# Hybrid convolution and pooling block with gated feed-forward and embedding gate

A Trainium2 kernel in raw Bass, and a series of changes to it. Each change is traced through the code, then its result is given.

The kernel gives each engine its own instruction stream in one block and orders the streams with named semaphores. The Sync engine loads weights and activations, the Scalar engine copies them into rounded high parts and evacuates PSUM, and GpSimd subtracts the low parts and forms the pooling windows. The Vector engine normalises rows, subtracts low parts, applies the SiLU product and adds residuals. TensorE forms each `product` from three matmuls of high and low parts, leaving out low times low. Rows of `act_hi` and `act_lo` hold normalised activations first, then `pw_raw` in half of row 2, then the mixer's outputs.

## The inputs

The reference program's inputs, by name, type and shape:

~~~text
x: float32 [1, 1024, 1024]
p: float32 [1, 1, 1024, 256]
g_mix: float32 [1, 1024]
w_in: float32 [1, 1024, 1536]
conv_w: float32 [1, 31, 512]
conv_b: float32 [1, 512]
ln_g: float32 [1, 512]
ln_b: float32 [1, 512]
pool_w: float32 [1, 4, 128, 128]
pool_scale: float32 [1, 512]
w_out: float32 [1, 1024, 1024]
g_ffn: float32 [1, 1024]
w_gate_up: float32 [1, 1024, 5632]
w_down: float32 [1, 2816, 1024]
g_ple_gate: float32 [1, 1024]
w_ple_gate: float32 [1, 1024, 1024]
w_ple_up: float32 [1, 256, 1024]
g_ple_post: float32 [1, 1024]
g_final: float32 [1024]
~~~

## The kernel

This version passes the check below. Parts that the changes do not touch are left out, as marked.

~~~python
from contextlib import ExitStack
import numpy as np
import concourse.bass as bass
from concourse import mybir
F32, F32R, BF16 = mybir.dt.float32, mybir.dt.float32r, mybir.dt.bfloat16
ALU, ACT = mybir.AluOpType, mybir.ActivationFunctionType
P = 128
EPS = 1e-6
BANK = 512
HEADPAD = 16
DMA = 16
def hybrid_block(nc, x, p, g_mix, w_in, conv_w, conv_b, ln_g, ln_b, pool_w, pool_scale, w_out,
                 g_ffn, w_gate_up, w_down, g_ple_gate, w_ple_gate, w_ple_up, g_ple_post,
                 g_final, out):
    SEQ, D = x.shape[1], x.shape[2]
    C = conv_w.shape[2]
    TAPS = conv_w.shape[1]
    GROUPS = pool_w.shape[1]
    F = w_down.shape[1]
    DP = p.shape[3]
    TT = SEQ // P
    KD = D // P
    KC = C // P
    KP = DP // P
    HALVES = SEQ // BANK
    HT = TT // HALVES
    NCH = F // (2 * P)
    PAD = TAPS - 1
    UW = PAD + SEQ
# ... lines 30 to 40 left out
    e_dram = nc.dram_tensor("e_scratch", (TT, P, D), F32, kind="Internal").ap()
    with ExitStack() as ctx:
        def sb(name, shape, dt=F32):
            return ctx.enter_context(nc.sbuf_tensor(name, shape, dt))
        def sem(name):
            return ctx.enter_context(nc.semaphore(name))
# ... lines 47 to 76 left out
        ps = ctx.enter_context(nc.psum_tensor("ps", [P, 8, BANK], F32))
        def cols_of(w, m):
            piece = w[:, 2 * (m % 2):2 * (m % 2) + 2, :].rearrange("p a (b n) -> p (a b) n", n=2 * P)
            return piece[:, :, (m // 2) * P:(m // 2 + 1) * P]
        def pair(b):
            return ps[:, b:b + 2, :].rearrange("p a b -> p (a b)")
# ... lines 83 to 122 left out
        pooled_lo = sem("pooled_lo")
        pw_hi_ok = sem("pw_hi_ok")
        pw_lo_ok = sem("pw_lo_ok")
        p_turned = sem("p_turned")
        p_copied = sem("p_copied")
# ... lines 128 to 141 left out
        silu_ok = sem("silu_ok")
        mix_lo_ok = sem("mix_lo_ok")
        const_mm = sem("const_mm")
        const_ok = sem("const_ok")
        rows_done = sem("rows_done")
        rows_added = sem("rows_added")
        gu_mm = sem("gu_mm")
        sig_ok = sem("sig_ok")
        gs_ok = sem("gs_ok")
        in_ok = sem("in_ok")
        in_hi = sem("in_hi")
        in_lo = sem("in_lo")
        pg_hi = sem("pg_hi")
        pg_lo = sem("pg_lo")
        pg_mm = sem("pg_mm")
        gate_ok = sem("gate_ok")
        eg_ok = sem("eg_ok")
        ge_ok = sem("ge_ok")
        res_ok = sem("res_ok")
        fin_ok = sem("fin_ok")
        N_IN, N_PLE, N_WO = 12, KP, KD
        N_TABLES = 2 + sum(2 << g for g in range(GROUPS))
        GU0 = N_IN + N_PLE + N_WO
        S_B, S_PLE, S_V, S_WOQ, S_WOU = 4, 8, 10, 14, 18
        V_STRIPE, V_GROUP = (2, 0, 3, 1), (3, 2, 1, 0)
        AB = [(0, c) for c in range(KC)] + [(1, c) for c in (2, 3, 0, 1)]
        LN_BANK = (6, 7, 4, 5)
        Q_AFTER = (3, 6)
        WO_BANK = (0, 2, 6, 0, 2, 0, 2, 0)
        def turn_bank(norm, t):
            return (6 - 2 * (t % 2), 6, 0)[norm]
        def ab_at(c):
            return (ws_hi, ws_lo, 2 * c) if c < 2 else (bs_hi, bs_lo, 2 * (c - 2))
        def q_place(s):
            return (wide[:, 0, 0:SEQ], wide[:, 0, 0:SEQ], wide[:, 3, 0:SEQ], scr[:, 0, :])[s]
        def sigmoid_b(n):
            return wide[:, 3, HEADPAD + (n % 2) * BANK:HEADPAD + (n % 2 + 1) * BANK]
        def silu_place(n):
            return ((gain[:, :], scr[:, 2, :]), (scr[:, 0, :], scr[:, 1, :]))[n // KC][n % 2]
        def cols_stripe(w, m):
            return w[:, m, :].rearrange("p (k n) -> p k n", k=KD)
        block = ctx.enter_context(nc.Block())
        @block.sync
        def _(sp):
            def load_gain(g):
                sp.dma_start(gain[:, :], g.partition_broadcast(P)).then_inc(gain_in, DMA)
            def load_cols(view, lo, hi):
                for j, first in enumerate((lo, hi)):
                    sp.dma_start(raw[:, 2 * j:2 * j + 2, :].rearrange("p a (b n) -> p (a b) n", n=256),
                                 view[:, :, bass.ds(first, 256)]).then_inc(raw_in[j], DMA)
            def load_pair(half, signals):
                for j, first in enumerate((0, C)):
                    piece = raw[:, 2 * j:2 * j + 2, :].rearrange("p a (b n) -> p (a b) n", n=256)
                    sp.dma_start(piece[:, :, half * P:(half + 1) * P],
                                 w_in_v[:, :, first + half * P:first + (half + 1) * P]).then_inc(signals[j], DMA)
            def load_rows(j, rows):
                sp.dma_start(raw[:, 2 * j:2 * j + 2, :], rows).then_inc(raw_in[j], DMA)
            def load_x(t, dst):
                sp.dma_start(dst, x_v[t]).then_inc(x_in[t], DMA)
# ... lines 201 to 209 left out
            load_x(7, xres[:, 7, :])
            sp.dma_start(scr[0:TAPS, 2, 0:C], conv_w[0]).then_inc(const_in, DMA)
            for n, src in enumerate((conv_b, ln_g, ln_b, pool_scale)):
                sp.dma_start(scr[KC * n:KC * (n + 1), 2, C:C + P], src[0].rearrange("(c p) -> c p", p=P))\
                  .then_inc(const_in, DMA)
            sp.wait_ge(w_lo, S_B)
            load_cols(w_in_v, 256, C + 256)
            sp.dma_start(raw_b[:, :, :].rearrange("p a (t d) -> p (a t) d", d=DP), p_v).then_inc(rawb_in, DMA)
            sp.dma_start(pw_raw[:, :].rearrange("p (g d) -> p g d", g=GROUPS),
                         pool_w[0].rearrange("g c d -> c g d")).then_inc(pw_in, DMA)
            sp.wait_ge(w_lo, S_PLE)
# ... lines 221 to 256 left out
            for j in range(2):
                sp.dma_start(wide[:, 2 + j, 0:D], e_dram[j]).then_inc(e_in[j], DMA)
            sp.wait_ge(wd_lo, 2 * NCH)
            sp.dma_start(raw_b[:, 0, :], g_ple_post[0].partition_broadcast(P)).then_inc(gfin_in, DMA)
# ... lines 261 to 264 left out
            for t in range(TT):
                if t + 2 < TT:
                    sp.wait_ge(ge_ok, t + 1)
                    sp.dma_start(wide[:, 2 + t % 2, 0:D], e_dram[t + 2]).then_inc(e_in[t % 2], DMA)
                sp.wait_ge(fin_ok, t + 1)
                sp.dma_start(out_v[t], scr[:, t % 2, :]).then_inc(out_stored[t % 2], DMA)
            for j in range(2):
                sp.wait_ge(out_stored[j], DMA * (TT // 2))
        @block.gpsimd
        def _(pool):
            def rms(n, ready, ms_done, done, k):
                pool.wait_ge(ready, k)
                pool.tensor_scalar(ss[:, n:n + 1], ss[:, n:n + 1], 1.0 / D, EPS, ALU.mult, ALU.add)\
                    .then_inc(ms_done, 1)
                pool.wait_ge(ms_done, k)
                pool.tensor_tensor(rs[:, n:n + 1], ss[:, n:n + 1], neg_half[:, :], ALU.pow).then_inc(done, 1)
            def lo(dst, src, hi, done):
                pool.tensor_tensor(dst, src, hi.bitcast(F32), ALU.subtract).then_inc(done, 1)
            def split_cols(m, n, hi=ws_hi, lo_=ws_lo, at=None):
                pool.wait_ge(w_hi, n)
                at = m if at is None else at
                lo(cols_stripe(lo_, at), cols_of(raw, m), cols_stripe(hi, at), w_lo)
            def split_row(src, r, dst_hi, dst_lo, n):
                pool.wait_ge(w_hi, n)
                lo(dst_lo, src[:, r, :], dst_hi, w_lo)
            pool.memset(ident[:, :], 0.0).then_inc(ident_ok, 1)
            pool.memset(neg_half[:, :], -0.5).then_inc(tables_ok, 1)
            pool.wait_ge(ident_ok, 1)
            pool.affine_select(out=ident[:, :], in_=ident[:, :], compare_op=ALU.not_equal, fill=1.0,
                               base=0, pattern=[[-1, P]], channel_multiplier=1).then_inc(ident_ok, 1)
            pool.wait_ge(tables_ok, 1)
            def norm_1(t):
                rms(t, ss_ok, ms_ok, rs_ok, t + 1)
            norm_1(0)
            norm_1(1)
            norm_1(2)
            split_cols(0, 1)
            norm_1(3)
            split_cols(1, 2)
            norm_1(4)
            norm_1(5)
            norm_1(6)
            norm_1(7)
            split_cols(2, 3)
            split_cols(3, 4)
            pool.wait_ge(xn_ok, TT)
            pool.memset(u_all[:, :, 0:PAD], 0.0).then_inc(upad_ok, 1)
            for g in range(GROUPS):
                for n in range(2 << g):
                    pool.memset(head[:, g, n:n + 1], (2 << g) / (n + 1)).then_inc(tables_ok, 1)
            pool.memset(wide[:, :, 0:HEADPAD], 0.0).then_inc(tables_ok, 1)
            pool.wait_ge(tables_ok, N_TABLES)
            def gate_u(n):
                h, c = AB[n]
                pool.wait_ge(ab_ev, n + 1)
                u = u_all[:, c, PAD + h * BANK:PAD + (h + 1) * BANK]
                pool.tensor_tensor(u, u, sigmoid_b(n), ALU.mult).then_inc(u_ok, 1)
            def p_low(k):
                pool.wait_ge(p_copied, 2 * (k + 1))
                lo(bs_lo[:, k, :], scr[:, 2, :], bs_hi[:, k, :], p_lo_ok)
            gate_u(0)
            for m in range(2):
                split_cols(m, S_B + m + 1, bs_hi, bs_lo)
            gate_u(1)
            for m in range(2, 4):
                split_cols(m, S_B + m + 1, bs_hi, bs_lo)
            for n in (2, 3, 4):
                gate_u(n)
            p_low(0)
            gate_u(5)
            p_low(1)
            for r in range(KP):
                split_row(raw_b, r, bs_hi[:, 2 + r, :], bs_lo[:, 2 + r, :], S_PLE + r + 1)
            gate_u(6)
            for s in range(2):
                split_cols(V_STRIPE[s], S_V + s + 1, at=s)
            gate_u(7)
            for s in range(2, 4):
                split_cols(V_STRIPE[s], S_V + s + 1, at=s)
            steps = [0]
            def window(s):
                g = V_GROUP[s]
                src = wide[:, 3 * (s % 2), :]
                pool.wait_ge(v_ev, s + 1)
                for j in range(g + 1):
                    dst, sh = wide[:, 1 + j % 2, :], 1 << j
                    if j:
                        pool.wait_ge(win_step, steps[0])
                    steps[0] += 1
                    pool.tensor_tensor(dst[:, HEADPAD:], src[:, HEADPAD:],
                                       src[:, HEADPAD - sh:HEADPAD + SEQ - sh], ALU.add).then_inc(win_step, 1)
                    src = dst
                pool.wait_ge(win_step, steps[0])
                first = src[:, HEADPAD:HEADPAD + (2 << g)]
                pool.tensor_tensor(first, first, head[:, g, 0:2 << g], ALU.mult).then_inc(head_ok, 1)
                pool.wait_ge(head_ok, s + 1)
                pool.wait_ge(wv_ok, s + 1)
                pool.tensor_tensor(scr[:, s % 2, :], src[:, HEADPAD:], scr[:, s % 2, :], ALU.subtract)\
                    .then_inc(pooled_ok, 1)
                pool.wait_ge(pooled_ok, s + 1)
            def pooled_low(s):
                pool.wait_ge(pooled_hi, s + 1)
                lo(ws_lo[:, s, :], scr[:, s % 2, :], ws_hi[:, s, :], pooled_lo)
            def q_low(s):
                k = KC + V_GROUP[s]
                pool.wait_ge(q_copied, 2 * (s + 1))
                lo(act_lo[:, k, :], q_place(s), act_hi[:, k, :], q_lo_ok)
            def ln_rs(h):
                pool.wait_ge(var_ok, HT * (h + 1))
                for t in range(h * HT, (h + 1) * HT):
                    pool.tensor_tensor(lrs[:, t:t + 1], mv[:, t, 1:2], neg_half[:, :], ALU.pow).then_inc(lrs_ok, 1)
            def wo_q(j):
                split_row(raw, 3 - j, bs_hi[:, 3 - j, :], bs_lo[:, 3 - j, :], S_WOQ + j + 1)
            window(0)
            ln_rs(0)
            window(1)
            pooled_low(0)
            window(2)
            pool.wait_ge(pw_hi_ok, 1)
            lo(act_lo[:, 2, BANK:2 * BANK], pw_raw[:, :], act_hi[:, 2, BANK:2 * BANK], pw_lo_ok)
            pooled_low(1)
            window(3)
            q_low(0)
            pooled_low(2)
            q_low(1)
            pooled_low(3)
            wo_q(0)
            q_low(2)
            wo_q(1)
            q_low(3)
            wo_q(2)
            wo_q(3)
            for j, k in enumerate((2, 3, 0, 1)):
                split_row(raw, k, ws_hi[:, k, :], ws_lo[:, k, :], S_WOU + j + 1)
            e_cols = slice(4 * TT, 5 * TT)
            pool.wait_ge(e_sq, TT)
            pool.tensor_scalar(ss[:, e_cols], ss[:, e_cols], 1.0 / D, EPS, ALU.mult, ALU.add).then_inc(e_ms, 1)
            pool.wait_ge(e_ms, 1)
            for t in range(TT):
                n = 4 * TT + t
                pool.tensor_tensor(rs[:, n:n + 1], ss[:, n:n + 1], neg_half[:, :], ALU.pow).then_inc(e_rs, 1)
# ... lines 406 to 412 left out
            def ffn_splits(i, last):
                for f in range(2):
                    pool.wait_ge(wd_hi, i * 2 + (f + 1))
                    lo(bs_lo[:, f, :], raw_b[:, f, :], bs_hi[:, f, :], wd_lo)
                for m in range(4):
                    if last:
                        split_row(raw, m, ws_hi[:, m, :], ws_lo[:, m, :], GU0 + 4 * NCH + m + 1)
                    else:
                        split_cols(m, i * 4 + (GU0 + 4 + m + 1))
            with pool.Fori(0, NCH - 1) as i:
                ffn_splits(i, False)
            ffn_splits(NCH - 1, True)
            def times_post(t):
                pool.wait_ge(e_in[t % 2], DMA * (t // 2 + 1))
                if t == 0:
                    pool.wait_ge(gfin_in, 2 * DMA)
                e = wide[:, 2 + t % 2, 0:D]
                pool.tensor_tensor(e, e, raw_b[:, 0, :], ALU.mult).then_inc(eg_ok, 1)
            for t in range(TT):
                rms(2 * TT + t, ss_ok, ms_ok, rs_ok, 2 * TT + t + 1)
# ... lines 433 to 439 left out
        def _(act):
            def copy(dst, src, done, scale=1.0):
                act.activation(dst, src, ACT.Copy, scale=scale).then_inc(done, 1)
            def split_cols(m, raw_count, dst=ws_hi, at=None, signal=None):
                act.wait_ge((signal or raw_in)[m % 2], raw_count)
                copy(cols_stripe(dst, m if at is None else at), cols_of(raw, m), w_hi)
            def split_row(r, dst, raw_count):
                act.wait_ge(raw_in[r // 2], raw_count)
                copy(dst, raw[:, r, :], w_hi)
            def square(t, norm):
                n = norm * TT + t
                if n:
                    act.wait_ge(ss_ok, n)
                act.activation(junk[:, :], xres[:, t, :], ACT.Square, accum_out=ss[:, n:n + 1]).then_inc(ss_ok, 1)
            def turned_hi(t, norm):
                n = norm * TT + t
                for j in range(2):
                    act.wait_ge(turned, 2 * n + j + 1)
                    copy(act_hi[:, 4 * j:4 * j + 4, t * P:(t + 1) * P],
                         ps[:, turn_bank(norm, t) + j, :].rearrange("p (k s) -> p k s", k=4), act_hi_ok)
            def square_x(t):
                act.wait_ge(x_in[t], DMA)
                square(t, 0)
            def evac_ab(n):
                h, c = AB[n]
                b = 2 * (n % 2)
                act.wait_ge(ab_mm, n + 1)
                if n == 0:
                    act.wait_ge(upad_ok, 1)
                if n >= 2:
                    act.wait_ge(u_ok, n - 1)
                act.activation(u_all[:, c, PAD + h * BANK:PAD + (h + 1) * BANK], ps[:, b, :], ACT.Copy)
                act.activation(sigmoid_b(n), ps[:, b + 1, :], ACT.Sigmoid)\
                    .then_inc(ab_ev, 1)
            def copy_p(k):
                act.wait_ge(p_turned, k + 1)
                if k:
                    act.wait_ge(p_lo_ok, k)
                else:
                    act.wait_ge(const_mm, 1)
                act.activation(scr[:, 2, :], pair(6), ACT.Copy).then_inc(p_copied, 1)
                copy(bs_hi[:, k, :], pair(6), p_copied)
            square_x(0)
            square_x(1)
            turned_hi(0, 0)
            square_x(2)
            turned_hi(1, 0)
            square_x(3)
            turned_hi(2, 0)
            split_cols(0, DMA, signal=first_in)
            turned_hi(3, 0)
            split_cols(1, DMA, signal=first_in)
            square_x(4)
            square_x(5)
# ... lines 494 to 506 left out
                split_cols(m, 2 * DMA, bs_hi)
            for n in (2, 3, 4):
                evac_ab(n)
            copy_p(0)
            evac_ab(5)
            copy_p(1)
            act.wait_ge(rawb_in, 2 * DMA)
            for r in range(KP):
                copy(bs_hi[:, 2 + r, :], raw_b[:, r, :], w_hi)
            evac_ab(6)
            act.wait_ge(ab_mm, 7)
            for s in range(2):
                split_cols(V_STRIPE[s], 3 * DMA, at=s)
            evac_ab(7)
            for s in range(2, 4):
                split_cols(V_STRIPE[s], 3 * DMA, at=s)
            def evac_v(s):
                act.wait_ge(v_mm, s + 1)
                if s >= 2:
                    act.wait_ge(pooled_ok, s - 1)
                else:
                    act.wait_ge(u_ok, 2 * KC)
                copy(wide[:, 3 * (s % 2), HEADPAD:], pair(2 * (s % 2)), v_ev)
            def window_v(s):
                act.wait_ge(v_ev, s + 1)
                if s >= 2:
                    act.wait_ge(pooled_lo, s - 1)
                copy(scr[:, s % 2, :], wide[:, 3 * (s % 2), HEADPAD:], wv_ok, scale=float(2 << V_GROUP[s]))
            def pooled_high(s):
                act.wait_ge(pooled_ok, s + 1)
                act.wait_ge(v_mm, s + 1)
                copy(ws_hi[:, s, :], scr[:, s % 2, :], pooled_hi)
            def scale_shift(n):
                h, c = divmod(n, KC)
                y = silu_place(n)
                b = LN_BANK[c] if h else 6 + c % 2
                act.wait_ge(lnb_mm, n + 1)
                if n >= 2:
                    act.wait_ge(mix_lo_ok, n - 1)
                act.activation(y[:, 0:BANK], ps[:, b, :], ACT.Identity, bias=lnb[:, c:c + 1], scale=lng[:, c:c + 1])
                act.activation(y[:, BANK:2 * BANK], ps[:, b, :], ACT.Sigmoid, bias=lnb[:, c:c + 1],
                               scale=lng[:, c:c + 1]).then_inc(y_ok, 1)
            def evac_e(t):
                act.wait_ge(e_mm, t + 1)
                if t:
                    act.wait_ge(e_sq, t)
                act.activation(junk[:, :], pair(2 * (t % 2)), ACT.Square,
                               accum_out=ss[:, 4 * TT + t:4 * TT + t + 1]).then_inc(e_sq, 1)
                if t >= 2:
                    act.wait_ge(e_stored[t % 2], DMA * (t // 2))
                copy(raw_b[:, t % 2, :], pair(2 * (t % 2)), e_ok)
            def evac_q(s):
                g = V_GROUP[s]
                act.wait_ge(q_mm, s + 1)
                if s == 1:
                    act.wait_ge(q_lo_ok, 1)
                act.activation(q_place(s), pair(6), ACT.Copy, scale=qscale[:, g:g + 1]).then_inc(q_copied, 1)
                copy(act_hi[:, KC + g, :], pair(6), q_copied, scale=qscale[:, g:g + 1])
            def wo_q(j):
                if j == 0:
                    act.wait_ge(e_mm, TT)
                split_row(3 - j, bs_hi[:, 3 - j, :], 4 * DMA)
            evac_v(0)
            window_v(0)
            evac_v(1)
            window_v(1)
            act.wait_ge(const_ok, 3)
            pooled_high(0)
            scale_shift(0)
            scale_shift(1)
            evac_v(2)
            window_v(2)
            evac_v(3)
            act.wait_ge(pw_in, DMA)
            copy(act_hi[:, 2, BANK:2 * BANK], pw_raw[:, :], pw_hi_ok)
            evac_e(0)
            pooled_high(1)
            evac_e(1)
            window_v(3)
            evac_e(2)
            pooled_high(2)
            evac_e(3)
            scale_shift(2)
            scale_shift(3)
            evac_q(0)
            evac_e(4)
            evac_e(5)
            pooled_high(3)
            evac_e(6)
            evac_q(1)
            evac_e(7)
            wo_q(0)
            evac_q(2)
            wo_q(1)
            evac_q(3)
            wo_q(2)
            wo_q(3)
            for k in (2, 3, 0, 1):
                split_row(k, ws_hi[:, k, :], 5 * DMA)
            def square_after(t, norm, count):
                act.wait_ge(rows_added, count)
                square(t, norm)
            for t in range(HT):
                square_after(t, 1, 2 * (t + 1))
            for n in range(KC, 2 * KC):
                scale_shift(n)
# ... lines 613 to 629 left out
            def ffn(i, last):
                for f in range(2):
                    act.wait_ge(rawb_in, i * DMA + 3 * DMA)
                    act.wait_ge(rows_done, i * 16 + 16)
                    copy(bs_hi[:, f, :], raw_b[:, f, :], wd_hi)
                for f in range(2):
                    for h in range(HALVES):
                        s = 2 * f + h
                        act.wait_ge(gu_mm, i * 4 + (s + 1))
                        act.activation(wide[:, 0, (s % 2) * BANK:(s % 2 + 1) * BANK], ps[:, 2 * (s % 2), :],
                                       ACT.Sigmoid).then_inc(sig_ok, 1)
                        act.wait_ge(in_ok, i * 4 + (s + 1))
                        copy(bs_hi[:, 2 + f, h * BANK:(h + 1) * BANK],
# ... lines 643 to 661 left out
            def gate(t):
                act.wait_ge(pg_mm, t + 1)
                if t >= 2:
                    act.wait_ge(res_ok, t - 1)
                act.activation(wide[:, t % 2, 0:D], pair(2 + 2 * (t % 3)), ACT.Sigmoid).then_inc(gate_ok, 1)
            gate(0)
            turned_hi(TT - 1, 2)
# ... lines 669 to 674 left out
        def _(pe):
            def product(dst, w_hi_, w_lo_, m_hi, m_lo, start, stop):
                pe.matmul(dst, w_lo_, m_hi, start=start, stop=False)
                pe.matmul(dst, w_hi_, m_lo, start=False, stop=False)
                return pe.matmul(dst, w_hi_, m_hi, start=False, stop=stop)
            def cols_mm(bank, m, h, kk=range(KD), stripes=None):
                hi_, lo_ = stripes or (ws_hi, ws_lo)
                for k in kk:
                    w = slice(k * P, (k + 1) * P)
                    mv_ = slice(h * BANK, (h + 1) * BANK)
                    last = product(ps[:, bank, :], hi_[:, m, w], lo_[:, m, w],
                                   act_hi[:, k, mv_], act_lo[:, k, mv_], k == 0, k == KD - 1)
                return last
            def rows_mm(bank0, t, ks, stripes, first, final, rows=None):
                lasts = []
                for d in range(2):
                    for j, k in enumerate(ks):
                        hi_, lo_, r = stripes(k)
                        c = slice(d * BANK, (d + 1) * BANK)
                        r_hi, r_lo = rows or (act_hi, act_lo)
                        last = product(ps[:, bank0 + d, :], r_hi[:, k, t * P:(t + 1) * P],
                                       r_lo[:, k, t * P:(t + 1) * P], hi_[:, r, c], lo_[:, r, c],
                                       first and j == 0, final and j == len(ks) - 1)
                    lasts.append(last)
                return lasts
# ... lines 700 to 715 left out
            def ab_part(n, j, kk=range(KD)):
                h, c = AB[n]
                hi_, lo_, m = ab_at(c)
                return cols_mm(2 * (n % 2) + j, m + j, h, kk, (hi_, lo_))
# ... lines 720 to 728 left out
            for n in range(1, 2 * KC):
# ... lines 730 to 746 left out
                if n in (4, 5):
# ... lines 748 to 752 left out
                    for h in range(HALVES):
                        for q in range(HT):
                            ins = pe.transpose(ps[:, 6 + h, q * P:(q + 1) * P],
                                               raw_b[:, :, :].rearrange("p a (t d) -> p (a t) d", d=DP)
                                               [:, h * HT + q, k * P:(k + 1) * P], ident[:, :])
                    ins.then_inc(p_turned, 1)
            def conv_turn(t):
                for c in range(KC):
                    ins = pe.transpose(ps[:, LN_BANK[t % 4], c * P:(c + 1) * P],
                                       conv_o[:, c, t * P:(t + 1) * P], ident[:, :])
                ins.then_inc(lnf_mm, 1)
            def normed_turn(h, c):
                b = LN_BANK[c] if h else 6 + c % 2
                if h == 0 and c >= 2:
                    pe.wait_ge(y_ok, c - 1)
                for q in range(HT):
                    t = h * HT + q
                    ins = pe.transpose(ps[:, b, q * P:(q + 1) * P], conv_o[:, c, t * P:(t + 1) * P], ident[:, :])
                ins.then_inc(lnb_mm, 1)
            for s in range(GROUPS):
                pe.wait_ge(w_lo, S_V + s + 1)
                if s < 2:
                    pe.wait_ge(ab_ev, 2 * KC - 1 + s)
                else:
                    pe.wait_ge(v_ev, s - 1)
                cols_mm(2 * (s % 2), s, 0)
                if s == 1:
                    pe.wait_ge(taps_done, (TAPS + 1) * KC)
                    pe.wait_ge(p_copied, 2 * KP)
                    for t in range(HT):
                        conv_turn(t)
                if s == 2:
                    pe.wait_ge(n_ok, HT)
                    normed_turn(0, 0)
                    normed_turn(0, 1)
                cols_mm(2 * (s % 2) + 1, s, 1).then_inc(v_mm, 1)
                if s == 2:
                    normed_turn(0, 2)
                    normed_turn(0, 3)
            def q_group(s):
                g = V_GROUP[s]
                pe.wait_ge(pooled_lo, s + 1)
                if s:
                    pe.wait_ge(q_copied, 2 * s)
                else:
                    pe.wait_ge(y_ok, KC)
                    pe.wait_ge(pw_lo_ok, 1)
                w = slice(BANK + g * P, BANK + (g + 1) * P)
                for h in range(HALVES):
                    mv_ = slice(h * BANK, (h + 1) * BANK)
                    last = product(ps[:, 6 + h, :], act_hi[:, 2, w], act_lo[:, 2, w],
                                   ws_hi[:, s, mv_], ws_lo[:, s, mv_], True, True)
                last.then_inc(q_mm, 1)
            pe.wait_ge(p_lo_ok, KP)
            pe.wait_ge(w_lo, S_PLE + KP)
            for t in range(TT):
                if t < 2:
                    pe.wait_ge(v_ev, 3 + t)
                else:
                    pe.wait_ge(e_ok, t - 1)
                rows_mm(2 * (t % 2), t, range(KP), lambda k: (bs_hi, bs_lo, 2 + k), True, True,
                        (bs_hi, bs_lo))[-1].then_inc(e_mm, 1)
                if t == Q_AFTER[0]:
                    q_group(0)
                if t == Q_AFTER[1]:
                    q_group(1)
            q_group(2)
            q_group(3)
            def wo_stripe(k):
                return (bs_hi, bs_lo, k - 4) if k >= 4 else (ws_hi, ws_lo, k)
            def rows_out(t, ks, first, final):
                for ins in rows_mm(WO_BANK[t], t, ks, wo_stripe, first, final):
                    if final:
                        ins.then_inc(rows_done, 1)
            def pair_step(k, first, final):
                for t in range(2):
                    rows_out(t, (k,), first, final)
# ... lines 830 to 880 left out
            def up_mm(f, h):
                cols_mm(2 * h, 2 * f, h)
                cols_mm(2 * h + 1, 2 * f + 1, h).then_inc(gu_mm, 1)
            def gate_up(i, f):
                pe.wait_ge(w_lo, i * 4 + (GU0 + 2 * f + 2))
                for h in range(HALVES):
                    if f:
                        pe.wait_ge(in_ok, i * 4 + (h + 1))
                    up_mm(f, h)
# ... lines 890 to 916 left out
            def pg_stripe(k):
                return (ws_hi, ws_lo, k) if k < 4 else (bs_hi, bs_lo, k - 4)
# ... lines 919 to 935 left out
        def _(dve):
            def lo(dst, src, hi, done):
                dve.tensor_tensor(dst, src, hi.bitcast(F32), ALU.subtract).then_inc(done, 1)
            def turned_lo(t, norm):
                n = norm * TT + t
                for j in range(2):
                    dve.wait_ge(act_hi_ok, 2 * n + j + 1)
                    at = (slice(None), slice(4 * j, 4 * j + 4), slice(t * P, (t + 1) * P))
                    lo(act_lo[at], ps[:, turn_bank(norm, t) + j, :].rearrange("p (k s) -> p k s", k=4),
                       act_hi[at], act_lo_ok)
            def normed(t, norm, gains):
                n = norm * TT + t
                if t == 0:
                    dve.wait_ge(gain_in, gains * DMA)
                dve.wait_ge(rs_ok, n + 1)
                if n >= 2:
                    dve.wait_ge(turned, 2 * n - 2)
                dve.scalar_tensor_tensor(out=scr[:, n % 2, :], in0=xres[:, t, :], scalar=rs[:, n:n + 1],
                                         in1=gain[:, :], op0=ALU.mult, op1=ALU.mult).then_inc(xn_ok, 1)
            normed(0, 0, 1)
            normed(1, 0, 1)
# ... lines 957 to 962 left out
            dve.tensor_copy(convw[:, :].rearrange("p (c k) -> p c k", c=KC)[:, :, 0:TAPS],
                            ps[:, 4, 0:KC * 32].rearrange("p (c k) -> p c k", c=KC)[:, :, 0:TAPS])\
                .then_inc(const_ok, 1)
            dve.tensor_copy(cvec[:, :], ps[:, 5, 0:4 * KC]).then_inc(const_ok, 1)
            dve.wait_ge(const_ok, 2)
            for g in range(GROUPS):
# ... lines 969 to 990 left out
            def layernorm(h):
                tiles = range(h * HT, (h + 1) * HT)
                for t in tiles:
                    dve.wait_ge(lnf_mm, t + 1)
                    dve.bn_stats(bst[:, t, :], ps[:, LN_BANK[t % 4], :]).then_inc(bn_ok, 1)
                for t in tiles:
                    dve.wait_ge(bn_ok, t + 1)
# ... lines 998 to 1001 left out
                for t in tiles:
                    dve.wait_ge(lrs_ok, t + 1)
                    dve.tensor_scalar(conv_o[:, :, t * P:(t + 1) * P],
                                      ps[:, LN_BANK[t % 4], :].rearrange("p (c s) -> p c s", c=KC),
                                      mv[:, t, 0:1], lrs[:, t:t + 1], ALU.subtract, ALU.mult).then_inc(n_ok, 1)
                dve.wait_ge(n_ok, (h + 1) * HT)
            def silu(n):
                h, c = divmod(n, KC)
                y = silu_place(n)
                at = (slice(None), c, slice(h * BANK, (h + 1) * BANK))
                dve.wait_ge(y_ok, n + 1)
                dve.tensor_tensor(y[:, 0:BANK], y[:, 0:BANK], y[:, BANK:2 * BANK], ALU.mult).then_inc(silu_ok, 1)
                dve.wait_ge(silu_ok, n + 1)
                dve.tensor_copy(act_hi[at], y[:, 0:BANK]).then_inc(mix_hi_ok, 1)
                dve.wait_ge(mix_hi_ok, n + 1)
                lo(act_lo[at], y[:, 0:BANK], act_hi[at], mix_lo_ok)
            def add_x(t):
                dve.wait_ge(x_in[t], 2 * DMA)
                for d in range(2):
                    dve.wait_ge(rows_done, 2 * t + d + 1)
                    c = slice(d * BANK, (d + 1) * BANK)
                    dve.tensor_tensor(xres[:, t, c], ps[:, WO_BANK[t] + d, :], raw_b[:, t % 2, c], ALU.add)\
                       .then_inc(rows_added, 1)
            with dve.Fori(0, KC) as c:
                dve.wait_ge(u_ok, c + 1)
                convolve(c, 0)
            layernorm(0)
            dve.wait_ge(u_ok, 2 * KC)
            with dve.Fori(0, 1) as c:
                convolve(c, 1)
            dve.wait_ge(v_mm, GROUPS)
            for n in range(KC):
                silu(n)
# ... lines 1035 to 1066 left out
            def inner(i):
                for s in range(4):
# ... lines 1069 to 1071 left out
                    dve.wait_ge(sig_ok, i * 4 + (s + 1))
                    dve.tensor_tensor(wide[:, 0, a], ps[:, b, :], wide[:, 0, a], ALU.mult).then_inc(gs_ok, 1)
                    dve.wait_ge(gs_ok, i * 4 + (s + 1))
                    if s >= 2:
                        dve.wait_ge(in_lo, i * 4 + (s - 1))
                    dve.tensor_tensor(wide[:, 1, a], wide[:, 0, a], ps[:, b + 1, :], ALU.mult).then_inc(in_ok, 1)
                    dve.wait_ge(in_hi, i * 4 + (s + 1))
                    at = (slice(None), 2 + f, slice(h * BANK, (h + 1) * BANK))
                    lo(bs_lo[at], wide[:, 1, a], bs_hi[at], in_lo)
                dve.wait_ge(in_lo, i * 4 + 4)
            def add_rows(i, t):
                for d in range(2):
                    n = 2 * t + d
                    dve.wait_ge(rows_done, i * 16 + (16 + n + 1))
                    x_ = xres[:, t, d * BANK:(d + 1) * BANK]
                    dve.tensor_tensor(x_, x_, ps[:, 4 + n % 4, :], ALU.add).then_inc(rows_added, 1)
            with dve.Fori(0, NCH - 1) as i:
                inner(i)
# ... lines 1090 to 1102 left out
            def gated(t):
                g = wide[:, t % 2, 0:D]
                dve.wait_ge(gate_ok, t + 1)
                dve.wait_ge(eg_ok, t + 1)
                dve.scalar_tensor_tensor(out=g, in0=g, scalar=rs[:, 4 * TT + t:4 * TT + t + 1],
                                         in1=wide[:, 2 + t % 2, 0:D], op0=ALU.mult, op1=ALU.mult)\
                    .then_inc(ge_ok, 1)
                dve.wait_ge(ge_ok, t + 1)
                dve.tensor_tensor(xres[:, t, :], xres[:, t, :], g, ALU.add).then_inc(res_ok, 1)
            def final(t):
                dve.wait_ge(rs_ok, 3 * TT + t + 1)
                if t >= 2:
                    dve.wait_ge(out_stored[t % 2], DMA * (t // 2))
                dve.scalar_tensor_tensor(out=scr[:, t % 2, :], in0=xres[:, t, :],
                                         scalar=rs[:, 3 * TT + t:3 * TT + t + 1], in1=raw_b[:, 1, :],
                                         op0=ALU.mult, op1=ALU.mult).then_inc(fin_ok, 1)
            dve.wait_ge(gfin_in, 2 * DMA)
            dve.wait_ge(e_rs, TT)
# ... lines 1121 to 1126 left out
INPUTS = ["x", "p", "g_mix", "w_in", "conv_w", "conv_b", "ln_g", "ln_b", "pool_w", "pool_scale", "w_out",
          "g_ffn", "w_gate_up", "w_down", "g_ple_gate", "w_ple_gate", "w_ple_up", "g_ple_post", "g_final"]
def kernel(**inputs):
    import concourse.bacc as bacc
    from concourse.bass_utils import run_bass_kernel_spmd
    nc = bacc.Bacc("TRN2", target_bir_lowering=False, num_devices=1, dynamic_dma_scratch_size=1024)
    arrays, args = {}, {}
    for name in INPUTS:
        a = np.ascontiguousarray(inputs[name])
        arrays[f"in_{name}"] = a
        args[name] = nc.dram_tensor(f"in_{name}", a.shape, mybir.dt.from_np(a.dtype), kind="ExternalInput").ap()
    out = nc.dram_tensor("out_x", inputs["x"].shape, F32, kind="ExternalOutput").ap()
    hybrid_block(nc, out=out, **args)
    return run_bass_kernel_spmd(nc, [arrays], core_ids=[0]).results[0]["out_x"]
~~~

## The check

Each version is built for the chip and then run in the instruction-level simulator with its race detector on. The run must end, and the outputs must be finite and agree with the reference within bounds. A version can fail by a data race (a PSUM bank conflict among them), a semaphore race, a deadlock, NaN or inf, wrong values, a read of memory that it has not written, or a refusal by the build. The simulator fills memory that was never written with NaN and refuses most reads of bytes that still belong to an earlier tile.

## Change 1, to the kernel above

~~~diff
--- before.py
+++ after.py
@@ -578,7 +578,7 @@
             window_v(2)
             evac_v(3)
             act.wait_ge(pw_in, DMA)
-            copy(act_hi[:, 2, BANK:2 * BANK], pw_raw[:, :], pw_hi_ok)
+            copy(act_hi[:, 2, 0:GROUPS * P], pw_raw[:, :], pw_hi_ok)
             evac_e(0)
             pooled_high(1)
             evac_e(1)
~~~

The change makes the Scalar engine write its copy of `pw_raw` to columns `0:GROUPS * P` of `act_hi[:, 2, :]` instead of `BANK:2 * BANK`. Two things are to be checked: whether the `act_hi` and `act_lo` columns that `q_group` reads still sum to `pw_raw` closely enough, and whether the newly written columns are free from the last `cols_mm` read until `silu(2)` fills them.

GpSimd still runs `lo(act_lo[:, 2, BANK:2 * BANK], pw_raw[:, :], act_hi[:, 2, BANK:2 * BANK], pw_lo_ok)`, and `q_group` slices `BANK + g * P` onward, so both use columns 512 to 1023. There `act_hi` keeps the normalised activations of tiles 4 to 7, and `act_lo` becomes `pw_raw` minus them. The two sum to `pw_raw` up to the rounding of `act_lo`. `product` omits only low times low, and `ws_lo` is the rounding remainder of the pooled row, so the error stays of rounding size.

Before the copy, columns 0 to 511 are last read by `cols_mm(2 * (s % 2), s, 0)` at `s` = 3. `evac_v(3)` waits for `v_mm` 4, raised by a later matmul. The Trainium skill ("TensorE: Matmul & The Clock Gate") states that matmuls complete in program order, so the copy, issued after that wait, follows the read.

The copy's `pw_hi_ok` precedes `pooled_low(1)` on GpSimd. `window_v(3)` waits for `pooled_lo` 2 ahead of `scale_shift(2)`, and `silu(2)` waits for `y_ok` 3. No printed read falls in between.

Verdict: it passes the check.

Result: the version passed the check.

## Change 2, to the kernel above

~~~diff
--- before.py
+++ after.py
@@ -381,7 +381,7 @@
             pooled_low(0)
             window(2)
             pool.wait_ge(pw_hi_ok, 1)
-            lo(act_lo[:, 2, BANK:2 * BANK], pw_raw[:, :], act_hi[:, 2, BANK:2 * BANK], pw_lo_ok)
+            lo(act_lo[:, 2, 0:GROUPS * P], pw_raw[:, :], act_hi[:, 2, 0:GROUPS * P], pw_lo_ok)
             pooled_low(1)
             window(3)
             q_low(0)
~~~

The change makes the GpSimd subtraction for `pw_raw` read `act_hi[:, 2, 0:GROUPS * P]` and write `act_lo[:, 2, 0:GROUPS * P]` instead of columns `BANK:2 * BANK`. Two things are to be checked: whether the `act_lo` columns that `q_group` reads hold values that keep its product within bounds, and whether the subtraction's accesses to row 2 are ordered before the writes of `silu(2)`.

`q_group` reads columns 512 to 1023 of row 2. The Scalar engine's copy puts rounded `pw_raw` into `act_hi` there. `act_lo` keeps what `turned_lo` wrote for tiles 4 to 7 under the first norm: normalised activations minus their rounded copies. In `product` the high part therefore carries the weights, and the low part adds a foreign but finite rounding remainder times `ws_hi`. The error is of rounding size, which keeps the product within bounds.

The subtraction touches columns 0 to 511. It waits for `pw_hi_ok`, issued after `evac_v(3)` passed `v_mm` 4, so every earlier `cols_mm` read is complete.

Next on GpSimd comes `pooled_low(1)`. The Trainium skill ("GPSIMD Engine Reference") states that a core starts an instruction after finishing its share of the one before, and that completion needs all eight cores. Hence `pooled_lo` 2 implies the subtraction is finished. `window_v(3)` waits for that count, `scale_shift(2)` follows it on the Scalar engine, and `silu(2)` waits for its `y_ok` 3. The writes of `silu(2)` come after.

Verdict: it passes the check.

Result: the version passed the check.

## Change 3, on top of change 2

~~~diff
--- before.py
+++ after.py
@@ -578,7 +578,7 @@
             window_v(2)
             evac_v(3)
             act.wait_ge(pw_in, DMA)
-            copy(act_hi[:, 2, BANK:2 * BANK], pw_raw[:, :], pw_hi_ok)
+            copy(act_hi[:, 2, 0:GROUPS * P], pw_raw[:, :], pw_hi_ok)
             evac_e(0)
             pooled_high(1)
             evac_e(1)
@@ -797,7 +797,7 @@
                 else:
                     pe.wait_ge(y_ok, KC)
                     pe.wait_ge(pw_lo_ok, 1)
-                w = slice(BANK + g * P, BANK + (g + 1) * P)
+                w = slice(g * P, (g + 1) * P)
                 for h in range(HALVES):
                     mv_ = slice(h * BANK, (h + 1) * BANK)
                     last = product(ps[:, 6 + h, :], act_hi[:, 2, w], act_lo[:, 2, w],
~~~

The change moves the high copy of `pw_raw` and the slice `w` in `q_group` to the first `GROUPS * P` columns of row 2, where the low part is already written. Two things are to be checked: whether the high copy follows the last `cols_mm` read of those `act_hi` columns, and whether every `q_group` read of row 2 precedes the writes of `silu(2)` there.

Before the copy, TensorE last reads columns 0 to 511 of `act_hi` row 2 in `cols_mm(2 * (s % 2), s, 0)` at `s` = 3. The fourth `v_mm` sits on a later matmul, and matmuls complete in program order. `evac_v(3)` waits for `v_mm` 4 ahead of the copy, so the copy is ordered after those reads. Copy, subtraction and `w` all name columns 0 to 511, so the parts match.

`silu(2)` has `h` = 0 and `c` = 2, so it writes `act_hi[:, 2, 0:BANK]` and `act_lo[:, 2, 0:BANK]`: the columns `q_group` now reads. `silu(2)` waits for `v_mm` 4 and `y_ok` 3, and neither stands for a `q_group` read. `q_group(0)` waits for `y_ok` 4. `scale_shift(3)`, which raises it, waited for `mix_lo_ok` 2, so only `silu(0)` and `silu(1)` are known to be finished.

The low-part write of `silu(2)` raises `mix_lo_ok` 3, which `q_group(0)` does not await. Its first matmul reads `act_lo` with no order against that write. This is a data race, and SiLU values can replace the pooling weights.

Verdict: it fails with a data race.

Result: the version failed with a data race.

~~~text
RaceCondition: Single-core race (core 0)
READ(act_lo) without proper synchronization with prior op WRITE(act_lo) which is DVE instruction #215, but this READ is only synchronized with DVE instructions through #212.
Prior Instruction I-4662 : DVE TensorTensor wait:S[mix_hi_ok]>=3 out=[dt.float32r@act_lo_set+2048:[[8192, 128], [1, 512]]] in=[dt.float32@gain_set:[[1024, 128], [1, 512]], dt.float32@act_hi_set+2048:[[8192, 128], [1, 512]]] op=AluOpType.subtract  update:S[mix_lo_ok]++1
Current Instruction I-1919 :  PE Matmult wait:S[pw_lo_ok]>=1 out=[dt.float32@ps_set+3072:[[4096, 128], [1, 512]]] in=[dt.float32r@ws_hi_set:[[4096, 128], [1, 512]], dt.float32r@act_lo_set+2432:[[8192, 128], [1, 128]]] start_tensor_calc=True stop_tensor_calc=False tile_size=(128, 128) tile_position=(0, 0) 
~~~
